# A change to a kernel

A Trainium2 kernel in raw Bass. Each change is traced through the code before it is run; then its result is given, and at the end why.

## The inputs

From the reference program:

~~~python
D_MODEL = 1024
BATCH = 1
SEQ = 512
DEPTH = 1
N_META = 16
BLOCK = 128
LEAD = BLOCK
FOX_HD = 64
FOX_HEADS = D_MODEL // FOX_HD
FOX_W = FOX_HEADS * FOX_HD
RET_HEADS = 4
RET_DK = D_MODEL // (2 * RET_HEADS)
RET_DV = 2 * RET_DK
RET_QK = RET_HEADS * RET_DK
RET_V = RET_HEADS * RET_DV
D_FF = ((8 * D_MODEL // 3 + 127) // 128) * 128
IN_SIZES = (FOX_W, FOX_W, FOX_W, FOX_HEADS, RET_QK, RET_QK, RET_V, RET_V, D_MODEL, D_MODEL)
N_IN = sum(IN_SIZES)
IN_SPLITS = [int(s) for s in np.cumsum(IN_SIZES)[:-1]]
EPS = 1e-6
GN_EPS = 1e-5
ROPE_BASE = 10000.0
FORGET_BIAS_INIT = 3.0
NEG = -1e30
_first_inputs = first_inputs
_narrow_inputs = first_inputs
CHUNK = 64
EPS_2 = 1e-5
N_BRANCH = 2
GMLP_BLOCK = 128
GMLP_WIDTH = 1024
GMLP_GROUPS = 8
GMLP_GDIM = GMLP_WIDTH // GMLP_GROUPS
SSM_INNER = 2 * D_MODEL
SSM_HEAD_DIM = 64
SSM_HEADS = SSM_INNER // SSM_HEAD_DIM
SSM_GROUPS = 4
SSM_HPG = SSM_HEADS // SSM_GROUPS
SSM_STATE = 128
SSM_CONV = 4
SSM_CHUNK = CHUNK
def setup_inputs(seed=0):
    out = dict(first_inputs(seed))
    for name, value in second_inputs(seed + 1).items():
        if name != "x":
            out[name + "_2"] = value
    for name, value in third_inputs(seed + 2).items():
        if name != "x":
            out[name + "_3"] = value
    return out
def setup_inputs(seed=0):
    import zlib
    import numpy as np
    out = dict(_drawn_inputs(seed))
    spreads = {}
    factors = {}
    for name, (base, spread) in spreads.items():
        noise = np.random.default_rng([zlib.crc32(name.encode()), seed]).standard_normal(out[name].shape)
        drawn = base * np.exp(spread * noise) if base else spread * noise
        out[name] = jnp.asarray(drawn.astype(out[name].dtype))
    for name, factor in factors.items():
        out[name] = (out[name] * factor).astype(out[name].dtype)
    return out
~~~

## The kernel

This version passes the check below. Parts that the changes do not touch are left out, as marked.

~~~python
from contextlib import ExitStack
import numpy as np
import concourse.bass as bass
from concourse import mybir
F32 = mybir.dt.float32
ALU = mybir.AluOpType
ACT = mybir.ActivationFunctionType
AX = mybir.AxisListType
P = 128
T = 512
META = 16
TM = T + META
HALF = TM // 2
NT = T // P
D = 1024
KD = D // P
# ... lines 17 to 29 left out
def cols(buf, start, width, rows=P, row0=0):
# ... lines 31 to 55 left out
    def wait(self, n=None):
        self.eng.wait_ge(*self.sem(self.n if n is None else n))
class Product:
    def __init__(self, stream, weights, kt, slots, columns, width, ksplit=1, depth=None):
        self.stream, self.kt, self.slots, self.columns, self.width, self.ksplit = stream, kt, slots, columns, width, ksplit
# ... lines 61 to 73 left out
    def slot(self, u):
        s = self.slot_of(u)
        return self.stream.ring[:, s * SLOT:s * SLOT + self.kt * self.width].rearrange("p (k n) -> p k n", n=self.width)
# ... lines 77 to 81 left out
        kt = min(self.kt, self.depth - k0)
        for c0, width, column in self.columns(k // self.ksplit):
# ... lines 84 to 93 left out
    def wait_full(self, pe, k):
        s = self.slot_of(k % WEIGHT_SLOTS)
        pe.wait_ge(self.stream.full[s], self.loads[s] + (k // WEIGHT_SLOTS + 1) * 16 * self.parts)
    def done(self, group):
        return self.stream.used, self.first + (group + 1) * self.ksplit
# ... lines 99 to 111 left out
        self.plans = []
        self.at = 0
    def run(self, eng, plan, ahead=True):
# ... lines 115 to 122 left out
class Kernel:
    def __init__(self, nc, ctx):
        self.nc, self.ctx = nc, ctx
        self.sems = Semaphores(nc, ctx, 146)
        self.own_act, self.own_dve, self.own_pool = (Own(ctx.enter_context(nc.semaphore(f"own_{name}"))) for name in ("act", "dve", "pool"))
        self.stream = WeightStream(nc, ctx)
        self.ps = ctx.enter_context(nc.psum_tensor("psum", [P, 8 * T], F32))
        self.ident, self.ones, self.head_ones, self.causal = (self.sb(ctx, name, P) for name in ("identity", "ones", "head_ones", "causal_mask"))
# ... lines 131 to 137 left out
    def bank(self, b, width=T, rows=P, at=0):
        return self.ps[0:rows, b * T + at:b * T + at + width]
    def wide(self, b, width, rows=P):
        return self.bank(b, rows=rows) if width == T else self.ps[0:rows, b * T:(b + 2) * T].rearrange("p (h n) -> p h n", n=T)[:, :, 0:HALF]
    def sb(self, ctx, name, width, rows=P):
        return ctx.enter_context(self.nc.sbuf_tensor(name, [rows, width], F32))
# ... lines 144 to 146 left out
    def __init__(self, K, X, U, gain, eps, made, width=T, bank=6):
        self.K, self.X, self.U, self.gain, self.eps, self.made, self.width, self.first_bank = K, X, U, gain, eps, made, width, bank
# ... lines 149 to 174 left out
        act.activation(self.u(c), self.x(c), ACT.Copy, scale=self.gain(c)).then_inc(self.unscaled.h, 1)
# ... lines 176 to 195 left out
        K, own = self.K, self.K.own_act.of(act)
        r = self.r() if self.width == T else split(self.r())
        act.wait_ge(*self.summed(1))
        own(act.activation(r, K.wide(self.first_bank, self.width), ACT.Ln, scale=1.0 / D, bias=K.eps[self.eps][:, :]))
# ... lines 200 to 214 left out
        act.activation(self.u(c), self.x(c), ACT.Copy, scale=self.gain(c)).then_inc(self.unscaled.h, 1)
# ... lines 216 to 235 left out
class DoubleNorm(ScaledNorm):
# ... lines 237 to 251 left out
        K = self.K
# ... lines 253 to 262 left out
        act.activation(self.u(c), self.x(c), ACT.Copy, scale=self.K.gains[:, c:c + 1]).then_inc(self.unscaled.h, 1)
# ... lines 264 to 275 left out
    def late_sum_pe(self, pe):
        for c in (KD - 2, KD - 1):
            pe.wait_ge(*self.squared(c + 1))
            first = self.sum_of(pe, 6, self.square(c), start=False, stop=c == KD - 1)
            second = self.sum_of(pe, 7, self.second_square(c), start=False, stop=c == KD - 1)
        first.then_inc(self.summed.h, 1)
        second.then_inc(self.summed.h, 1)
    def root_act(self, act):
        K, own, r, second = self.K, self.K.own_act.of(act), self.first_r, self.second_r
        act.wait_ge(*self.summed(1))
        own(act.activation(r, K.bank(6), ACT.Ln, scale=1.0 / D, bias=K.eps[self.eps][:, :]))
        own.wait()
        act.activation(second, r, ACT.Exp, scale=-1.0).then_inc(self.rooted.h, 1)
# ... lines 289 to 291 left out
        own(act.activation(second, second, ACT.Ln, scale=1.0 / D, bias=K.eps[self.second_eps][:, :]))
        own.wait()
        act.activation(second, second, ACT.Exp, scale=-0.5).then_inc(self.rooted.h, 1)
    def scale_dve(self, dve, done):
        K, own, first, second = self.K, self.K.own_dve.of(dve), self.first_r, self.second_r
# ... lines 297 to 306 left out
class FeedForward:
    BANK = {1: 6, 2: 0, 6: 1, 3: 2, 4: 3, 5: 4, 7: 5}
    UP_ORDER, DOWN_ORDER = (1, 2, 3, 6, 5, 7, 4), (1, 2, 6, 5, 7, 3, 4)
    def __init__(self, K, X, U, up, down, norm, width=T, conv=None, out=None):
        self.K, self.X, self.U, self.up, self.down, self.norm, self.width, self.conv, self.out = K, X, U, up, down, norm, width, conv, out
# ... lines 312 to 316 left out
        self.one, self.three, self.five, self.copied = (take(self.jobs) for _ in range(4))
# ... lines 318 to 324 left out
    def work(self, at, width=None):
        return self.K.work[:, at:at + (self.H if width is None else width)]
    def hidden(self, a, part=None):
        at = a * self.width
# ... lines 329 to 340 left out
        at = self.BANK[m] * T
# ... lines 342 to 348 left out
        K = self.K
# ... lines 350 to 366 left out
        K, own = self.K, self.K.own_pool.of(pool)
        n, pairs = self.weights_of(plan, k)
        at = plan.slot_of(k) * SLOT
# ... lines 370 to 406 left out
        K, norm, up = self.K, self.norm, self.up
# ... lines 408 to 425 left out
        K, up = self.K, plan is self.up
# ... lines 427 to 456 left out
        elif m in (2, 6):
            pe.wait_ge(*self.read_three(j))
        elif m in (5, 7):
# ... lines 460 to 467 left out
        kt, part = {1: (0, 0), 2: (1, 0), 3: (1, 1), 7: (0, 1)}[m]
# ... lines 469 to 480 left out
        kt, half = {1: (0, 0), 2: (1, 0), 3: (1, 1), 7: (0, 1)}[m]
# ... lines 482 to 515 left out
    def silu_act(self, act, g):
        gate = self.acc(0) if self.conv else self.work(self.c_at(g), self.width)
# ... lines 518 to 546 left out
        K, norm = self.K, self.norm
# ... lines 548 to 591 left out
        K, own = self.K, self.K.own_dve.of(dve)
# ... lines 593 to 600 left out
        before = [own(dve.tensor_scalar(acc[ct], raw[ct], weight[ct][0], vector(K, name_b)(channel[ct]), ALU.mult, ALU.add))
                  for ct in range(2)]
# ... lines 603 to 617 left out
        own, at, up = self.K.own_dve.of(dve), 2 * c * TM, self.up.groups
# ... lines 619 to 635 left out
        self.buf, self.width, self.top = buf, width, 0
    def put(self, width):
        at = self.top
        self.top += width
        assert self.top <= self.width, (self.top, self.width)
        return at
    def __call__(self, at, width, rows=slice(0, P)):
        return self.buf[rows, at:at + width]
    def blocks(self, at, count, stride, width, rows=slice(0, P)):
# ... lines 645 to 648 left out
    def two(self, first, second, count, stride, width, rows=slice(0, P)):
        return self.strided(first, (stride, count), (second - first, 2), (1, width), rows=rows)
def by(ap, n):
    return ap.rearrange("p (x n) -> p x n", n=n)
# ... lines 653 to 661 left out
        self.buf, self.pitch, self.start, self.stride, self.work, self.sums = buf, pitch, start, stride, work, sums
    def tile(self, c, part):
        at = self.start + c * self.stride + part * self.H
# ... lines 665 to 668 left out
        at = self.sums(i, p)
# ... lines 670 to 673 left out
        kt, part = {1: (0, 0), 2: (1, 0), 3: (1, 1), 7: (0, 1)}[m]
# ... lines 675 to 692 left out
class Sevens:
# ... lines 694 to 696 left out
    def __init__(self, K, plans, banks, sums_at, parts_at, made=None, after=None, by_token=()):
        self.K, self.banks, self.sums_at, self.parts_at, self.made = K, banks, sums_at, parts_at, made
        self.after, self.by_token = after, by_token
# ... lines 700 to 703 left out
        self.one, self.copied, self.three, self.read_three, self.five, self.read_five = (take(n) for _ in range(6))
# ... lines 705 to 707 left out
    def job(self, plan, c=0):
        return self.jobs.index((plan, c))
    def slot(self, plan, k):
        return self.slots.index((plan, k))
# ... lines 712 to 717 left out
    def bank(self, x):
        return by(self.K.bank(self.banks[x]), self.H)
# ... lines 720 to 725 left out
        plan, k = self.slots[n]
        return self.K.stream.used, plan.first + (2 * k + 2 if plan in self.by_token else k + 1)
    def sums_pool(self, pool, n, before_last=lambda: None):
        K, own = self.K, self.K.own_pool.of(pool)
        plan, k = self.slots[n]
        if plan in self.by_token:
            self.token_sums_pool(pool, n)
            return self.last_token_sums_pool(pool, n)
        at, pairs = plan.slot_of(k) * SLOT, plan.kt // 2
# ... lines 735 to 748 left out
        plan, k = self.slots[n]
# ... lines 750 to 756 left out
        plan, k = self.slots[n]
# ... lines 758 to 770 left out
        return sum(plan in self.by_token for plan, _ in self.slots[:n])
# ... lines 772 to 776 left out
        i, kt = {1: (0, 0), 2: (0, 1), 4: (1, 1), 7: (1, 0)}[m]
        return plan.slot((2 * k + i) % WEIGHT_SLOTS)[:, 2 * p + kt, 0:256]
    def token_job_pe(self, pe, j, source, ready):
        plan, c = self.jobs[j]
# ... lines 781 to 803 left out
        i, kt = {1: (0, 0), 2: (0, 1), 4: (1, 1), 7: (1, 0)}[m]
        return plan.slot(k % WEIGHT_SLOTS)[:, 2 * p + kt, i * P:(i + 1) * P]
    def job_pe(self, pe, j, source, ready, by_pair=False):
        K = self.K
        plan, c = self.jobs[j]
        if plan in self.by_token:
# ... lines 810 to 840 left out
    def done(self, j):
        plan, c = self.jobs[j]
        if plan in self.by_token:
            return plan.done(c) if c % 2 else self.halfway(c // 2 + 1)
        return plan.done(c)
# ... lines 846 to 919 left out
HALF_BANK = 256
# ... lines 921 to 926 left out
class FirstMixer:
    def __init__(self, K, d, tables, X, U, plans, scratch, norm):
        self.K, self.d, self.tables, self.X, self.U, self.plans, self.scratch, self.norm = K, d, tables, X, U, plans, scratch, norm
        self.V = lambda name: vector(K, name)
# ... lines 931 to 936 left out
        work, at = K.work, lambda start: lambda i, p: start + i * 2 * T + p * HALF_BANK
# ... lines 938 to 945 left out
        A = self.A = Arena(self.K.work, WORK)
# ... lines 947 to 954 left out
        self.km, self.sums, self.cm = A.put(FOX_PAIRS * 2 * META), A.put(TM), A.put(FOX_HEADS * META)
# ... lines 956 to 963 left out
        self.fz, self.fm, self.fa, self.one, self.cmask = (self.rv + i * TM for i in range(5))
# ... lines 965 to 976 left out
    def take_signals(self):
        K = self.K
        self.s = {name: K.sems.take(n) for name, n in dict(
# ... lines 980 to 982 left out
            k_done=4, squared=12, summed=12, rooted=12, tile_read=12, km_ready=16, u_ready=1, vm_made=2, vm_read=2,
# ... lines 984 to 987 left out
            k_turned=4, k_scaled=4, ret_scored=4, decayed=4, qx_ready=4, states=4, stated=4, ret_out=4, deviated=4, rooted_ret=4,
# ... lines 989 to 1029 left out
    def weights(self, sp, name):
        self.K.stream.run(sp, self.plans[name])
# ... lines 1032 to 1278 left out
    def weigh_heads_pe(self, pe, first):
# ... lines 1280 to 1284 left out
        for u in (first, first + 2):
            i = self.units()[u][2]
            for t in range(i + 1):
                for h in range(2):
                    last = pe.matmul(self.pair_bank(pair)[half(h), i * P:(i + 1) * P], A(self.v + t * D + (2 * pair + h) * 64, 64),
                                     A(self.pts[(u + h) % 4] + t * P, P), start=u % PAIR_UNITS == 0 and t == 0, stop=False,
                                     skip_group_check=True)
# ... lines 1292 to 1517 left out
    def scalar(self, act):
        K, A, S, V = self.K, self.A, self.s, self.V
# ... lines 1520 to 1643 left out
    def retention_act(self, act):
        K, A, S, V = self.K, self.A, self.s, self.V
# ... lines 1646 to 1661 left out
    def late_side_act(self, act, ends, slot):
        A, S, V, D = self.A, self.s, self.V, self.side
# ... lines 1664 to 1683 left out
    def vector(self, dve):
        K, A, S, V = self.K, self.A, self.s, self.V
# ... lines 1686 to 1854 left out
    def retention_dve(self, dve, own):
        K, A, S, V = self.K, self.A, self.s, self.V
# ... lines 1857 to 1860 left out
        for h in range(RET_HEADS):
# ... lines 1862 to 1868 left out
            for c in range(1, NT):
                own.wait()
                step = dve.scalar_tensor_tensor(out=R[c], in0=R[c - 1], scalar=A(self.zeta + RET_HEADS + h, 1),
# ... lines 1872 to 1905 left out
    def late_side_dve(self, dve, own, ends, slot):
        S, D = self.s, self.side
# ... lines 1908 to 1927 left out
    def outputs_dve(self, dve, own):
        A, S, D = self.A, self.s, self.outs
        dve.wait_ge(*S["ret_out"](RET_HEADS))
        dve.wait_ge(*S["gb_open"](8))
        D = self.side
# ... lines 1933 to 1959 left out
class SecondMixer:
# ... lines 1961 to 2052 left out
    def weights(self, sp, name):
        self.K.stream.run(sp, self.plans[name])
# ... lines 2055 to 2065 left out
    def done(self, place):
        name, c, plan = self.channel(place)
        return plan.done(c // 2) if c % 2 else self.s["first"](place // 2 + 1)
# ... lines 2069 to 2348 left out
    def scalar(self, act):
        K, A, S, V = self.K, self.A, self.s, self.V
# ... lines 2351 to 2387 left out
        D = self.dense
# ... lines 2389 to 2421 left out
    def gate_act(self, act, j, at, bias, name):
        plan, c = self.dense.jobs[j]
        act.wait_ge(*self.dense.read_all(j + 1))
        for t in (2 * c, 2 * c + 1):
            gate = self.A(at + t * T, T)
# ... lines 2427 to 2437 left out
    def begin_act(self, act, j):
        S = self.s
        act.wait_ge(*self.side.read_all(j + 1))
        for i in range(2):
            t = 2 * j + i
            act.activation(self.A(self.xs + t * T, T), self.raw(i), ACT.Identity, scale=self.V("ssm_conv_w_2")(3 * 24 + t),
                           bias=self.V("ssm_conv_b_2")(t)).then_inc(S["begun"].h, 1)
# ... lines 2445 to 2455 left out
    def gelu_act(self, act, j):
# ... lines 2457 to 2459 left out
        gate = A(at, 2 * T) if j < 4 else A.strided(at, (2 * D, 2), (1, T))
# ... lines 2461 to 2519 left out
    def vector(self, dve):
        K, A, S, V = self.K, self.A, self.s, self.V
# ... lines 2522 to 2646 left out
    def taps_dve(self, dve, own, j):
        for i in range(2):
# ... lines 2649 to 2651 left out
            for n in range(1, 4):
                step = dve.scalar_tensor_tensor(out=x[:, n:T], in0=raw[:, 0:T - n], scalar=self.V("ssm_conv_w_2")((3 - n) * 24 + t), in1=x[:, n:T],
# ... lines 2654 to 2659 left out
    def times_dve(self, dve, own):
# ... lines 2661 to 2664 left out
        dve.wait_ge(*self.plans["dt"].done(0))
# ... lines 2666 to 2692 left out
    def convolve_dve(self, dve, own, place):
# ... lines 2694 to 2696 left out
        dve.wait_ge(*self.done(place))
        own(dve.tensor_scalar(acc, bank, tap[0], self.V("ssm_conv_b_2")(t), ALU.mult, ALU.add))
        for n in range(1, 4):
            own.wait()
            step = dve.scalar_tensor_tensor(out=acc[:, n:T], in0=bank[:, 0:T - n], scalar=tap[n], in1=acc[:, n:T], op0=ALU.mult, op1=ALU.add)
# ... lines 2702 to 2760 left out
    def normalize_dve(self, dve, own, g):
# ... lines 2762 to 2769 left out
        dve.tensor_tensor(vn, vn, self.every_block(self.bias, g), ALU.add).then_inc(S["normed"].h, 1)
# ... lines 2771 to 2790 left out
NSA_HEADS = 8
NSA_GROUPS = 2
CMP_BLOCK = 32
CMP_STRIDE = 16
CMP = (T - CMP_BLOCK) // CMP_STRIDE + 1
CW = 32
BUCKETS = 32
BIAS_W = T
# ... lines 2799 to 2801 left out
KK = CMP_BLOCK // 2
GATE_W = 3 * NSA_HEADS
# ... lines 2804 to 2811 left out
class ThirdMixer:
    def __init__(self, K, d, tables, X, U, plans, scratch, norm):
# ... lines 2814 to 2818 left out
        norm.first_r = self.A(self.tmp, T)
    def places(self):
# ... lines 2821 to 2826 left out
        self.bias = A.put(7 * 2 * T)
        self.w1, self.kv2, self.win = self.bias, self.bias + 4096, self.bias + 5120
        self.ks = self.bias + NSA_HEADS * BIAS_W
        self.q = A.put(4 * T)
        self.vv = A.put(2 * T + HEAD)
        self.L, self.pt = A.put(3 * T), A.put(2 * T)
        self.lc, self.ptc = A.put(8 * CW), A.put(2 * P)
        self.kc, self.vbd = A.put(2 * CW), A.put(8 * HEAD)
# ... lines 2835 to 2841 stand in the diff
        self.tmp = A.put(T)
        self.q_raw, self.k_raw, self.kv_raw = self.mixed, self.mixed + 4 * T, self.r
        self.sq_q, self.sq_k = self.L, self.mixed + 6 * T
# ... lines 2845 to 2847 left out
        self.lcs = (self.lc, rest + 3 * T, rest + 3 * T + 8 * CW, self.tmp)
        self.f = [self.mixed + i * T for i in range(4)] + [self.L + i * T for i in range(5)] + [rest + i * T for i in range(4)]
        nsa_top = A.top
        A.top = self.bias + (-self.bias) % P
# ... lines 2852 to 2855 left out
        self.masks = self.tmp
# ... lines 2857 to 2859 left out
        self.be, self.ce = (self.low, self.lora), (self.starts, self.hid_k)
        self.g2 = self.k
        self.bn, self.cn = 0, 4 * T
    def take_signals(self):
        K = self.K
        self.s = {name: K.sems.take(n) for name, n in dict(
# ... lines 2866 to 2873 stand in the diff
            scored=64, scaled=64, probs=64, weighted=64, turned=64, copied=64, weighed=16, y_copied=4,
            c_scored=4, c_biased=4, c_probs=4, c_weighted=4, c_turned=4, c_copied=4, c_weighed=4, c_cleared=1).items()}
    def take_scan_signals(self):
        K = self.K
        self.z = {name: K.sems.take(n) for name, n in dict(
# ... lines 2879 to 2882 left out
            mean=4, squared=4, var=4, inverse=4, lifted=4, logged=2, gate=4, gate_copied=4,
            scaled=4, shifted=4, out=4, out_even=4).items()}
        self.made = K.sems.take(KD)
# ... lines 2886 to 2893 stand in the diff
        sp.dma_start(A(self.seen, 1), tb["cmp_seen"]).then_inc(S["const_a"].h, 16)
        for at, src in ((self.w2, d["cmp_w2_3"][0][0]), (self.w2 + HEAD, d["cmp_w2_3"][0][1])):
# ... lines 2896 to 2900 left out
        sp.dma_start(A(self.lora, T, half(0)), d["w2_3"][0]).then_inc(S["lora_landed"].h, 16)
        sp.dma_start(A(self.lora, T, half(1)), d["a2_3"][0]).then_inc(S["lora_landed"].h, 16)
# ... lines 2903 to 2909 stand in the diff
        self.weights(sp, "rwkv_in")
        sp.wait_ge(*S["y_copied"](4))
# ... lines 2912 to 2915 left out
        self.weights(sp, "w_out3")
    def weights(self, sp, name):
        self.K.stream.run(sp, self.plans[name])
    def gpsimd(self, pool):
# ... lines 2920 to 2922 left out
        pool.memset(A(self.lc, 8 * CW), 0.0)
        pool.memset(A(self.kc, 2 * CW), 0.0)
# ... lines 2925 to 2931 stand in the diff
            pool.wait_ge(*S["summed_w"](t + 1))
            pool.tensor_tensor(f["sg"], f["cl"], f["sg"], ALU.subtract).then_inc(S["ex_ready"].h, 1)
            pool.wait_ge(*S["kk_ready"](t + 1))
            pool.tensor_tensor(f["ma"], f["a"], f["kk"], ALU.mult).then_inc(S["ma_ready"].h, 1)
# ... lines 2936 to 2948 left out
    def feature_buffers(self, t):
        at = [self.A(x, T) for x in self.f]
        odd = t % 2
        return dict(sg=at[9 if odd else 0], a=at[10 if odd else 1], sq=at[11 if odd else 2], cl=at[12 if odd else 3],
                    kk=at[4], ma=at[5], k2=at[6], t1=at[7], e_pos=at[8])
    def chunks_of(self, t, which):
        return by(self.A(self.ar + which * 4 * T + t * T, T), CHUNK)
    def tensor(self, pe):
        S = self.s
        self.norm.early_sum_pe(pe)
        self.nsa_in_pe(pe)
# ... lines 2960 to 2969 stand in the diff
        self.rwkv_slot_pe(pe, 1)
        self.hidden_pe(pe)
        pe.wait_ge(*S["k_scaled"](1))
        for b in range(2):
            pe.wait_ge(*S["q_ready"](b + 1))
# ... lines 2975 to 2980 stand in the diff
        self.second_pe(pe)
        self.kk_sum_pe(pe, 0)
# ... lines 2983 to 2999 left out
    def nsa_in_pe(self, pe):
        K, A, S, U, plan = self.K, self.A, self.s, self.U, self.plans["nsa_in"]
# ... lines 3002 to 3024 left out
        for t in range(NT):
            for kt in range(KD):
                last = pe.matmul(K.bank(6 + t // 2, 256, P, (t % 2) * 256), U[:, kt * TM + t * P:kt * TM + (t + 1) * P],
                                 plan.slot(3)[:, kt, 0:256], start=kt == 0, stop=kt == KD - 1)
# ... lines 3029 to 3049 stand in the diff
    def rwkv_tile_pe(self, pe, n):
        K, S, plan = self.K, self.s, self.plans["rwkv_in"]
# ... lines 3052 to 3054 left out
        if n < 3:
            pe.wait_ge(*(S["q_squared"](4) if n < 2 else S["kv_copied"](2)))
# ... lines 3057 to 3061 left out
        last.then_inc(*((K.stream.used, 1) if ct else (S["rw_done"].h, 1)))
    def rwkv_done(self, n):
# ... lines 3064 to 3077 stand in the diff
        pe.wait_ge(*S["const_b"](16 * 6))
        pe.matmul(K.bank(2, HEAD, 2 * CMP), A(self.hid_k, 2 * CMP), A(self.w2, HEAD), start=True, stop=True)
        for g in range(NSA_GROUPS):
            last = pe.matmul(K.bank(2, HEAD, P, (1 + g) * HEAD), A(self.hid_v + g * P, P), A(self.w2 + HEAD, HEAD), start=True, stop=True)
        last.then_inc(S["second"].h, 1)
    def turn_kc_pe(self, pe):
        K, A, S = self.K, self.A, self.s
        pe.wait_ge(*S["kc_scaled"](1))
        pe.transpose(K.bank(2, 2 * CMP, P, 256), A(self.kx + HEAD, 2 * HEAD, slice(0, 2 * CMP)), K.ident[0:2 * CMP, 0:2 * CMP])\
            .then_inc(S["kc_turned"].h, 1)
    def lora_pe(self, pe, t):
        K, A, S = self.K, self.A, self.s
        f = self.lora + t * P
        if t == 0:
            pe.wait_ge(*S["low_ready"](1))
            pe.wait_ge(*S["lora_landed"](16 * 2))
            pe.wait_ge(*S["k_ready"](2))
# ... lines 3095 to 3098 left out
    def kk_sum_pe(self, pe, t):
        K, S = self.K, self.s
        pe.wait_ge(*S["kk_squared"](t + 1))
        if t == 0:
            pe.wait_ge(*S["kv_copied"](2))
# ... lines 3104 to 3106 left out
    def bonus_pe(self, pe, t):
        K, S = self.K, self.s
        pe.wait_ge(*S["t1_ready"](t + 1))
        if t == 0:
            pe.wait_ge(*S["activated"](2))
        elif t == 1:
            pe.wait_ge(*S["kc_ready"](2))
            pe.wait_ge(*S["vbd_ready"](8))
# ... lines 3115 to 3119 left out
    TILES = (3, 0, 2, 1)
# ... lines 3121 to 3128 left out
    def attention_pe(self, pe):
# ... lines 3130 to 3132 left out
        pe.wait_ge(*S["k_ready"](2))
        pe.wait_ge(*S["cleared"](1))
        pe.wait_ge(*S["kc_ready"](2))
        pe.wait_ge(*S["bonus_copied"](4))
        for s in range(n + 5):
            if s < n:
                i, _, j, g, br = units[s]
# ... lines 3140 to 3156 left out
    def weigh_four_pe(self, pe, units, four):
# ... lines 3158 to 3164 left out
        for tile in range(2):
            i, _, _, g, br = units[4 * four + tile]
            for t in range(i + 1):
                for u in (4 * four + tile, 4 * four + 2 + tile):
                    last = pe.matmul(self.y_half(i, g, units[u][2]), A(self.vv + t * 2 * P + br * P + g * HEAD, HEAD),
                                     A(self.pts[u % 5] + t * P, P), start=four % 8 == 0 and t == 0, stop=br == 1 and t == i,
                                     skip_group_check=True)
        last.then_inc(S["weighed"].h, 1)
    def compressed_pe(self, pe, x, part):
# ... lines 3174 to 3185 left out
        else:
            pe.wait_ge(*S["c_copied"](x + 1))
            for g in range(NSA_GROUPS):
                for j in range(4):
                    last = pe.matmul(self.y_half(i, g, j), A(self.vbd + g * 256 + j * HEAD, HEAD), A(self.ptc + g * P, P),
                                     start=False, stop=True, skip_group_check=True)
            last.then_inc(S["c_weighed"].h, 1)
    def scalar(self, act):
        K, A, S, V = self.K, self.A, self.s, self.V
        plan = self.plans["nsa_in"]
        self.norm.root_act(act)
        for i in range(2):
            act.wait_ge(*S["kv_scaled"](i + 1))
            for par in range(2):
                for g in range(NSA_GROUPS):
                    last = act.activation(A(self.kv2 + i * T + g * 256, 256, half(par)),
                                          A(self.kv_raw + i * T, T, half(g))[:, par:T:2], ACT.Copy)
        last.then_inc(S["kv_laid"].h, 1)
        for t in range(NT):
            act.wait_ge(*(S["q_done"](t + 1) if t < NT - 1 else plan.done(2)))
            act.activation(A(self.q_raw + t * T, T), K.bank(2 + t), ACT.Copy)
# ... lines 3207 to 3214 stand in the diff
                act.activation(A.blocks(self.vv + at, 2, 2 * P, P), bank[:, :, P:2 * P], ACT.Copy).then_inc(S["kv_copied"].h, 1)
        act.wait_ge(*S["q_means"](1))
# ... lines 3217 to 3224 stand in the diff
            act.wait_ge(*S["q_turned"](j + 1))
            act.activation(A(self.q + j * T, T), K.bank(j), ACT.Copy, scale=V("q_norm_g_3")(0)).then_inc(S["q_ready"].h, 1)
        act.wait_ge(*S["rw_ready"](2))
# ... lines 3228 to 3233 stand in the diff
            for g in range(NSA_GROUPS):
                last = act.activation(A(self.ks + (2 * g + b) * T, T, half(g)), K.bank(b)[half(g)], ACT.Copy,
# ... lines 3236 to 3245 stand in the diff
        self.rwkv_stay_act(act, 2)
        self.root_kk_act(act, 0)
        self.exps_act(act, 0)
        act.wait_ge(*S["kc_means"](1))
        act.activation(A(self.kms, 1, slice(0, 2 * CMP)), A(self.kms, 1, slice(0, 2 * CMP)), ACT.Sqrt).then_inc(S["kc_rooted"].h, 1)
# ... lines 3251 to 3255 left out
        act.wait_ge(*S["kc_turned"](1))
        for g in range(NSA_GROUPS):
            act.activation(A(self.kc + g * CW, CMP, half(g)), K.ps[half(g), 2 * T + 256 + g * CMP:2 * T + 256 + (g + 1) * CMP], ACT.Copy,
                           scale=A(self.ngain, 1, half(g))).then_inc(S["kc_ready"].h, 1)
# ... lines 3260 to 3283 left out
    def lora_act(self, act, t):
# ... lines 3285 to 3288 left out
        elif t == 1:
            act.wait_ge(*S["k_turned"](2))
# ... lines 3291 to 3294 left out
        act.activation(f["a"], K.bank(1), ACT.Sigmoid, bias=V("a0_3")(t)).then_inc(S["lora_read"].h, 1)
# ... lines 3296 to 3315 left out
    def bonus_act(self, act, t):
        S = self.s
        act.wait_ge(*S["bonus_summed"](t + 1))
        act.activation(self.A(self.bonus + t * T, T), self.K.bank(3 - t % 2), ACT.Copy).then_inc(S["bonus_copied"].h, 1)
    def attention_act(self, act):
# ... lines 3321 to 3323 left out
        for s in range(n + 3):
            if s >= 3:
# ... lines 3326 to 3330 left out
                act.activation(A(self.pts[u % 5], (i + 1) * P), K.bank(2 + u % 2, (i + 1) * P), ACT.Copy).then_inc(S["copied"].h, 1)
# ... lines 3332 to 3338 left out
            if s < n and step == 5:
                act.wait_ge(*S["c_biased"](x + 1))
                seen = by(A(self.lcs[x], 8 * CW), CW)[:, :, 0:8 * self.TILES[x] + 7]
                act.activation(seen, seen, ACT.Exp, scale=-SCALE).then_inc(S["c_probs"].h, 1)
            if s < n and step == 10:
# ... lines 3344 to 3346 left out
                act.activation(A(self.ptc, 2 * P), K.bank(6, 2 * P, P, 2 * P), ACT.Copy).then_inc(S["c_copied"].h, 1)
# ... lines 3348 to 3352 left out
    def copy_y_act(self, act, x):
# ... lines 3354 to 3357 left out
        act.activation(A.blocks(self.mixed + i * P, NT, T, P), by(K.bank(self.y_bank_of(i)), P), ACT.Copy).then_inc(S["y_copied"].h, 1)
    def vector(self, dve):
        K, A, S, V = self.K, self.A, self.s, self.V
# ... lines 3361 to 3370 left out
        for i in range(2):
            by_stride = A(self.kv2 + i * T, T).rearrange("p (g c b) -> p b g c", g=NSA_GROUPS, b=8)
            for a in range(2):
                pos = cols(K.vectors, K.column["cmp_pos_3"] + i * KK + a * 8, 8)
                dve.tensor_tensor(A(self.win + (i * KK + a * 8) * 2 * CMP, 8 * 2 * CMP).rearrange("p (b g c) -> p b g c", b=8, g=NSA_GROUPS),
                                  by_stride[:, :, :, a:a + CMP], pos.unsqueeze(2).unsqueeze(3).to_broadcast([P, 8, NSA_GROUPS, CMP]),
                                  ALU.add).then_inc(S["windows"].h, 1)
        self.norm.settle_dve(dve)
        for t in range(NT):
            dve.wait_ge(*S["q_squared"](t + 1))
# ... lines 3381 to 3384 left out
        dve.wait_ge(*S["kv_copied"](4))
        own(dve.tensor_reduce(A(self.ms + 32, 16), by(A(self.sq_k, 2 * T), HEAD), AX.X, ALU.add))
        own.wait()
        dve.tensor_scalar(A(self.ms + 32, 16), A(self.ms + 32, 16), 1.0 / HEAD, 1e-6, ALU.mult, ALU.add).then_inc(S["k_means"].h, 1)
# ... lines 3389 to 3396 left out
        dve.wait_ge(*S["k_rooted"](1))
# ... lines 3398 to 3400 left out
        dve.tensor_tensor(k_heads, k_heads, spread(A(self.ms + 32, 16), HEAD), ALU.mult).then_inc(S["k_scaled"].h, 1)
        self.rwkv_shift_dve(dve, 0)
        dve.wait_ge(*S["gates_read"](1))
        gate = A(self.gates, GATE_W)[:, 0:GATE_W:3]
        dve.tensor_scalar(gate, gate, A(self.seen, 1), None, ALU.mult).then_inc(S["gates_read"].h, 1)
# ... lines 3406 to 3427 left out
    def compressed_keys_dve(self, dve, own):
# ... lines 3429 to 3431 left out
        dve.wait_ge(*S["second"](1))
        own(dve.tensor_tensor(x, K.bank(2, HEAD, 2 * CMP), A(self.b2k, HEAD, rows), ALU.add))
        for g in range(NSA_GROUPS):
            for rep in range(4):
                part = slice(32 * rep, 32 * rep + 32)
                dve.tensor_tensor(A(self.vbd + g * 256 + rep * HEAD, HEAD, part), K.ps[part, 2 * T + (1 + g) * HEAD:2 * T + (2 + g) * HEAD],
                                  A(self.b2v, HEAD, part), ALU.add).then_inc(S["vbd_ready"].h, 1)
# ... lines 3439 to 3442 left out
        dve.tensor_scalar(ms, ms, 1.0 / HEAD, 1e-6, ALU.mult, ALU.add).then_inc(S["kc_means"].h, 1)
    def scale_compressed_dve(self, dve, own):
# ... lines 3445 to 3447 left out
        dve.wait_ge(*S["kc_rooted"](1))
# ... lines 3449 to 3485 left out
    def attention_dve(self, dve, own):
# ... lines 3487 to 3493 left out
        for s in range(n + 1):
            if s < n:
                i, _, j, g, br = units[s]
# ... lines 3497 to 3503 left out
            if s:
                u = s - 1
                i, _, j, g, br = units[u]
# ... lines 3507 to 3517 left out
    def compressed_scores_dve(self, dve, own, x):
        K, A, S = self.K, self.A, self.s
        i, seen = self.TILES[x], 8 * self.TILES[x] + 7
# ... lines 3521 to 3523 left out
        bias = by(A(self.bias, NSA_HEADS * BIAS_W), BIAS_W)[:, :, first:first + CMP_STRIDE * (seen - 1) + 1:CMP_STRIDE]
# ... lines 3525 to 3534 left out
    def compressed_share_dve(self, dve, own, x):
        A, S = self.A, self.s
        i, seen = self.TILES[x], 8 * self.TILES[x] + 7
# ... lines 3538 to 3593 left out
    def scan_pe(self, pe):
# ... lines 3595 to 3727 left out
        for t in N:
# ... lines 3729 to 3732 left out
            for h, c, e in self.pairs():
                at = (b + 1 + h) * T + c * P
                right = A.strided(self.v + t * T + (h * NT + c) * CHUNK, (self.an - self.v, 2), (1, CHUNK), rows=half(e))
                last = pe.matmul(K.ps[half(e), at:at + P], at_inv(t)(h * NT + c, e), right, start=True, stop=True,
                                 skip_group_check=True)
# ... lines 3738 to 3883 left out
    def scan_act(self, act):
# ... lines 3885 to 3887 left out
        def copy(dst, src, name):
            act.activation(dst, src, ACT.Copy).then_inc(Z[name].h, 1)
# ... lines 3890 to 3938 left out
        for t in N:
            act.wait_ge(*Z["gate"](t + 1))
# ... lines 3941 to 3956 left out
    def scan_dve(self, dve):
        K, A, S, Z, V = self.K, self.A, self.s, self.z, self.V
# ... lines 3959 to 4040 left out
        for ct in range(KD):
# ... lines 4042 to 4044 left out
            dve.wait_ge(*(Z["out_even"](ct // 2 + 1) if ct % 2 == 0 else plan.done(ct // 2)))
# ... lines 4046 to 4054 left out
def block(start, step=256, width=256):
    return lambda k: [(0, width, k * step + start)]
def pair(second):
    return lambda k: [(0, P, k * P), (P, P, k * P + second)]
def plan_weights(K, d):
    S, plans = K.stream, {}
    def add(name, weights, kt, slots, columns, width=256, ksplit=1, depth=None):
        plans[name] = Product(S, weights, kt, slots, columns, width, ksplit, depth)
# ... lines 4063 to 4069 left out
    add("ret_q", w, KD, 2, block(3088))
    add("ret_k", w, KD, 2, block(3600))
    add("ret_v", w, KD, 4, block(4112))
    late = dict(ret_g=(w, 5136), gate_a1=(w, 6160), w_o_fox=(d["w_o_fox"][0], 0), gate_b1=(w, 6160 + D))
    plans["late"] = MixedProduct(S, [(late[name][0], late[name][1] + c * 256) for name, c in LATE], KD)
    add("w_o_ret", d["w_o_ret"][0], KD, 4, block(0))
    add("w_out1", d["w_out"][0], KD, 4, block(0))
    add("ffn2_up", d["w_ffn2_in"][0], KD, KF, pair(FF))
    add("ffn2_down", d["w_ffn2_out"][0], KD, 3 * KD // 2, block(0), 256, 3, KF)
    w = d["w_in_2"][0]
    add("dt", w, KD, 1, block(9216, 0, SSM_HEADS), SSM_HEADS)
    add("bc", w, KD, 4, block(6144 + 2 * D))
    add("xs", w, KD, 8, block(6144))
    add("gmlp_u", w, KD, 4, block(2048))
    add("gmlp_v", w, KD, 4, block(3072))
    add("ssm_z", w, KD, 8, block(4096))
    add("gate_a2", w, KD, 4, block(0))
    add("w_proj_a", d["w_proj_a_2"][0], KD, 4, block(0))
    add("gate_b2", w, KD, 4, block(1024))
    add("w_proj_b", d["w_proj_b_2"][0], KD, 8, block(0), 256, 2)
    add("w_out2", d["w_out_2"][0], KD, 4, block(0))
# ... lines 4091 to 4097 stand in the diff
    add("ffn_down3", d["ffn_down_3"][0], KD, 3 * KD // 2, block(0), 256, 3, KF)
    return plans
def start_gains(K):
    return slice(K.column["norm_ffn1"], K.column["norm_ffn1"] + KD)
# ... lines 4102 to 4107 left out
def start_sync(sp, K, d, tables, X, up):
# ... lines 4109 to 4114 left out
    rest = slice(gains.stop, VECTOR_ROWS)
    sp.dma_start(K.vectors[:, rest], d["vectors"][:, rest]).then_inc(K.tables_landed.h, 16)
    for dst, name in ((K.ident, "ident"), (K.head_ones, "head_ones"), (K.causal, "causal")):
        sp.dma_start(dst[:, :], tables[name]).then_inc(K.tables_landed.h, 16)
def three_blocks_kernel(nc, d, tables, columns, scratch, sums, out):
    with ExitStack() as ctx:
# ... lines 4121 to 4125 left out
        V = lambda name: vector(K, name)
# ... lines 4127 to 4272 left out
~~~

## The check

Each version is built for the chip and then run in the instruction-level simulator with its race detector on. The run must end, and the outputs must be finite and agree with the reference within bounds. A version can fail by a data race, a semaphore race, a deadlock, NaN or inf, wrong values, a read of memory that it has not written, or a refusal by the build. The simulator fills memory that was never written with NaN and refuses most reads of bytes that still belong to an earlier tile.

## Change 1, to the kernel above

~~~diff
--- before.py
+++ after.py
@@ -2835,7 +2835,7 @@
         self.hid_k, self.hid_v = A.put(2 * CMP), A.put(8 * CW)
         self.w2, self.b2k, self.b2v = A.put(2 * HEAD), A.put(HEAD), A.put(HEAD)
         self.kx = A.put(3 * HEAD)
-        self.gates, self.gw, self.seen = A.put(NT * GATE_W), A.put(KD * GATE_W), A.put(1)
+        self.gates, self.gw, self.seen = A.put(NT * GATE_W), A.put(HALF_BANK + GATE_W), A.put(1)
         self.ms, self.kms, self.ngain = A.put(48), A.put(1), A.put(3)
         self.stat_min, self.stat_sum = A.put(64), A.put(64)
         self.tail, self.cmp_stat = A.put(8), A.put(24)
@@ -2866,8 +2866,8 @@
             const_a=16 * 4, const_b=16 * 6, bias_landed=16 * P // LINES, lora_landed=16 * 2, scan_landed=16,
             cleared=1, k_cleared=1, mix_weights=1,
             kv_laid=1, kv_scaled=2, windows=4, q_done=3, q_squared=4, q_means=1, q_rooted=1, q_scaled=4, q_turned=4, q_ready=4,
-            k_done=2, kv_copied=4, k_means=1, k_rooted=1, k_scaled=1, k_turned=2, k_ready=2, gates_done=1, gates_read=2,
-            hidden=2, activated=2, second=1, kc_means=1, kc_rooted=1, kc_scaled=1, kc_turned=1, kc_ready=2, vbd_ready=8,
+            k_done=2, kv_copied=4, k_means=1, k_rooted=1, k_scaled=1, k_turned=2, k_ready=2, gates_read=2,
+            hidden=1, hidden_copied=1, hidden_turned=1, activated=2, second=1, kc_means=1, kc_rooted=1, kc_scaled=1, kc_turned=1, kc_ready=2, vbd_ready=8,
             rw_done=14, rw_stay=14, rw_ready=14,
             low_ready=2, lora_done=4, lora_read=4, kk_squared=4, kk_summed=4, kk_rooted=4, summed_w=4, ex_ready=4, exps=4,
             kk_ready=4, ma_ready=4, r_ready=4, features=4, t1_ready=4, bonus_summed=4, bonus_copied=4, bonus_ready=4,
@@ -2886,8 +2886,8 @@
     def early_sync(self, sp):
         A, S, d, tb = self.A, self.s, self.d, self.tables
         sp.wait_ge(*self.norm.made(KD))
-        sp.dma_start(by(A(self.gw, KD * GATE_W), GATE_W),
-                       d["w_in_3"][0].rearrange("(k p) n -> p k n", p=P)[:, :, 1280:1280 + GATE_W]).then_inc(S["const_a"].h, 16)
+        sp.dma_start(A(self.gw, HALF_BANK + GATE_W), d["w_in_3"][0][(KD - 1) * P:KD * P, 1024:1024 + HALF_BANK + GATE_W])\
+            .then_inc(S["const_a"].h, 16)
         for i in range(2):
             sp.dma_start(by(A(self.w1 + i * KK * P, KK * P), P), d["cmp_w1_3"][0][i].rearrange("(k p) m -> p k m", p=P))\
                 .then_inc(S["const_a"].h, 16)
@@ -2903,7 +2903,8 @@
     def sync(self, sp):
         A, S, Z, d, tb = self.A, self.s, self.z, self.d, self.tables
         self.weights(sp, "nsa_in")
-        sp.wait_ge(*S["hidden"](2))
+        self.weights(sp, "nsa_last")
+        sp.wait_ge(*S["hidden"](1))
         for p in range(0, P, LINES):
             shifted = bass.AP(self.scratch.tensor, P - 1 - p, [[2 * T - 1, LINES], [2 * T * LINES, NSA_HEADS], [1, BIAS_W]])
             sp.dma_start(by(A(self.bias, NSA_HEADS * BIAS_W, slice(p, p + LINES)), BIAS_W), shifted).then_inc(S["bias_landed"].h, 16)
@@ -2925,7 +2926,7 @@
         pool.memset(A(self.hid_v, 8 * CW), 0.0)
         pool.memset(A(self.vv + 2 * T, HEAD), 0.0)
         pool.memset(A(self.vbd, 8 * HEAD), 0.0).then_inc(S["cleared"].h, 1)
-        pool.wait_ge(*S["hidden"](2))
+        pool.wait_ge(*S["hidden"](1))
         pool.memset(A(self.ks, 4 * T), 0.0).then_inc(S["k_cleared"].h, 1)
         for t in range(RWKV_TILES):
             f = self.feature_buffers(t)
@@ -2960,10 +2961,8 @@
         self.rwkv_slot_pe(pe, 0)
         for j in range(4):
             pe.wait_ge(*S["q_scaled"](4))
-            if j < 2:
-                pe.wait_ge(*S["kv_copied"](4))
-            elif j == 2:
-                pe.wait_ge(*S["gates_read"](1))
+            pe.wait_ge(*S["kv_copied"](4))
+            pe.wait_ge(*S["gates_read"](1))
             for t in range(NT):
                 last = pe.transpose(self.K.bank(j, P, P, t * P), self.A(self.sq_q + t * T + j * P, P), self.K.ident[:, :])
             last.then_inc(S["q_turned"].h, 1)
@@ -2975,6 +2974,7 @@
             for t in range(NT):
                 last = pe.transpose(self.K.bank(b, P, P, t * P), self.A(self.k_raw + t * 2 * P + b * P, P), self.K.ident[:, :])
             last.then_inc(S["k_turned"].h, 1)
+        self.turn_hidden_pe(pe)
         self.rwkv_tile_pe(pe, 4)
         self.lora_pe(pe, 0)
         self.rwkv_tile_pe(pe, 5)
@@ -3029,21 +3029,20 @@
             if t == 1:
                 last.then_inc(S["k_done"].h, 1)
         last.then_inc(K.stream.used, 1)
-        plan.wait_full(pe, 4)
+        plan, width = self.plans["nsa_last"], HALF_BANK + GATE_W
+        plan.wait_full(pe, 0)
         pe.wait_ge(*S["kv_laid"](1))
-        pe.wait_ge(*S["q_squared"](1))
         pe.wait_ge(*S["const_a"](16 * 4))
         for t in range(NT):
+            if t > 1:
+                pe.wait_ge(*S["q_squared"](t - 1))
             for kt in range(KD):
-                token_tile = U[:, kt * TM + t * P:kt * TM + (t + 1) * P]
-                last = pe.matmul(K.bank(t // 2, 256, P, (t % 2) * 256), token_tile, plan.slot(4)[:, kt, 0:256],
-                                 start=kt == 0, stop=kt == KD - 1)
-                gate = pe.matmul(K.bank(2, GATE_W, P, t * GATE_W), token_tile, A(self.gw + kt * GATE_W, GATE_W),
+                weights = plan.slot(0)[:, kt, 0:width] if kt < KD - 1 else A(self.gw, width)
+                last = pe.matmul(K.bank(t, width), U[:, kt * TM + t * P:kt * TM + (t + 1) * P], weights,
                                  start=kt == 0, stop=kt == KD - 1)
             if t == 1:
                 last.then_inc(S["k_done"].h, 1)
         last.then_inc(K.stream.used, 1)
-        gate.then_inc(S["gates_done"].h, 1)
     def rwkv_slot_pe(self, pe, k):
         for n in (2 * k, 2 * k + 1):
             self.rwkv_tile_pe(pe, n)
@@ -3064,14 +3063,22 @@
         return self.plans["rwkv_in"].done(n // 2) if n % 2 else self.s["rw_done"](n // 2 + 1)
     def hidden_pe(self, pe):
         K, A, S = self.K, self.A, self.s
+        pe.wait_ge(*S["windows"](4))
+        pe.wait_ge(*S["q_ready"](4))
+        for kk in range(KK):
+            for i in range(2):
+                last = pe.matmul(K.bank(3, P)[self.by_window(i)], A(self.win + (i * KK + kk) * 2 * CMP, 2 * CMP),
+                                 A(self.w1 + (i * KK + kk) * P, P), start=kk == 0, stop=kk == KK - 1, skip_group_check=True)
+        last.then_inc(S["hidden"].h, 1)
+    def by_window(self, i):
+        return slice(64 * i, 64 * i + 2 * CMP)
+    def turn_hidden_pe(self, pe):
+        K, A, S = self.K, self.A, self.s
+        pe.wait_ge(*S["hidden_copied"](1))
         for i in range(2):
-            pe.wait_ge(*S["windows"](2 * i + 2))
-            if i == 0:
-                pe.wait_ge(*S["q_ready"](4))
-            for kk in range(KK):
-                last = pe.matmul(K.bank(3, 2 * CMP, P, i * 2 * CMP), A(self.w1 + (i * KK + kk) * P, P),
-                                 A(self.win + (i * KK + kk) * 2 * CMP, 2 * CMP), start=kk == 0, stop=kk == KK - 1)
-            last.then_inc(S["hidden"].h, 1)
+            rows = self.by_window(i)
+            last = pe.transpose(K.bank(3, 2 * CMP, P, (2 + i) * P), A(self.tmp, P, rows), K.ident[rows, rows])
+        last.then_inc(S["hidden_turned"].h, 1)
     def second_pe(self, pe):
         K, A, S = self.K, self.A, self.s
         pe.wait_ge(*S["activated"](2))
@@ -3207,8 +3214,8 @@
             act.activation(A(self.sq_q + t * T, T), K.bank(2 + t), ACT.Square).then_inc(S["q_squared"].h, 1)
         for br in range(2):
             for b in range(2):
-                bank = by(K.bank((6 if br == 0 else 0) + b), 256)
-                act.wait_ge(*(S["k_done"](br + 1) if b == 0 else plan.done(3 + br)))
+                bank = by(K.ps[:, 2 * b * T:(2 * b + 2) * T], T) if br else by(K.bank(6 + b), 256)
+                act.wait_ge(*(S["k_done"](br + 1) if b == 0 else self.plans["nsa_last"].done(0) if br else plan.done(3)))
                 at = b * 4 * P + br * P
                 act.activation(A.blocks(self.k_raw + at, 2, 2 * P, P), bank[:, :, 0:P], ACT.Copy)
                 act.activation(A.blocks(self.sq_k + at, 2, 2 * P, P), bank[:, :, 0:P], ACT.Square)
@@ -3217,8 +3224,8 @@
         act.activation(A(self.ms, 32), A(self.ms, 32), ACT.Sqrt).then_inc(S["q_rooted"].h, 1)
         act.wait_ge(*S["k_means"](1))
         act.activation(A(self.ms + 32, 16), A(self.ms + 32, 16), ACT.Sqrt).then_inc(S["k_rooted"].h, 1)
-        act.wait_ge(*S["gates_done"](1))
-        act.activation(A(self.gates, NT * GATE_W), K.bank(2, NT * GATE_W), ACT.Sigmoid).then_inc(S["gates_read"].h, 1)
+        act.activation(by(A(self.gates, NT * GATE_W), GATE_W), by(K.ps[:, 0:NT * T], T)[:, :, HALF_BANK:HALF_BANK + GATE_W],
+                       ACT.Sigmoid).then_inc(S["gates_read"].h, 1)
         act.wait_ge(*S["mix_weights"](1))
         self.rwkv_stay_act(act, 0)
         for j in range(4):
@@ -3228,6 +3235,11 @@
         act.activation(A(self.low, T, half(0)), A(self.low, T, half(0)), ACT.Tanh).then_inc(S["low_ready"].h, 1)
         act.activation(A(self.glow, T), A(self.glow, T), ACT.Sigmoid).then_inc(S["low_ready"].h, 1)
         self.rwkv_stay_act(act, 1)
+        act.wait_ge(*S["hidden"](1))
+        for i in range(2):
+            rows = self.by_window(i)
+            last = act.activation(A(self.tmp, P, rows), K.bank(3, P)[rows], ACT.Copy)
+        last.then_inc(S["hidden_copied"].h, 1)
         for b in range(2):
             act.wait_ge(*S["k_cleared"](1))
             act.wait_ge(*S["k_turned"](b + 1))
@@ -3236,10 +3248,10 @@
                                       scale=A(self.ngain + 1 + b, 1, half(g)))
             last.then_inc(S["k_ready"].h, 1)
         act.wait_ge(*S["cleared"](1))
-        act.wait_ge(*S["hidden"](2))
-        act.activation(A(self.hid_k, 2 * CMP), K.bank(3, 2 * CMP), ACT.Gelu_apprx_tanh, bias=V("cmp_b1_3")(0)).then_inc(S["activated"].h, 1)
+        act.wait_ge(*S["hidden_turned"](1))
+        act.activation(A(self.hid_k, 2 * CMP), K.bank(3, 2 * CMP, P, 2 * P), ACT.Gelu_apprx_tanh, bias=V("cmp_b1_3")(0)).then_inc(S["activated"].h, 1)
         act.activation(by(A(self.hid_v, 8 * CW), CW)[:, :, 0:CMP].rearrange("p (g x) n -> p g x n", g=NSA_GROUPS),
-                       by(K.bank(3, 2 * CMP, P, 2 * CMP), CMP).unsqueeze(2).to_broadcast([P, NSA_GROUPS, 4, CMP]),
+                       by(K.bank(3, 2 * CMP, P, 3 * P), CMP).unsqueeze(2).to_broadcast([P, NSA_GROUPS, 4, CMP]),
                        ACT.Gelu_apprx_tanh, bias=V("cmp_b1_3")(1)).then_inc(S["activated"].h, 1)
         self.square_kk_act(act, 0)
         self.lora_act(act, 0)
@@ -4091,7 +4103,8 @@
     add("ffn_up2", d["ffn_w_up_2"][0], KD, KF, pair(FF))
     add("ffn_down2", d["ffn_w_down_2"][0], KD, 3 * KD // 2, block(0), 256, 3, KF)
     w = d["w_in_3"][0]
-    add("nsa_in", w, KD, 5, lambda k: [(0, 256, (512, 0, 256, 768, 1024)[k])])
+    add("nsa_in", w, KD, 4, lambda k: [(0, 256, (512, 0, 256, 768)[k])])
+    add("nsa_last", w, KD - 1, 1, block(1024, 0, HALF_BANK + GATE_W), HALF_BANK + GATE_W)
     add("rwkv_in", w, KD, RWKV_IN // 2, lambda k: [(P * i, P, 1304 + P * RWKV_ORDER[2 * k + i]) for i in range(2)])
     add("w_out3", d["w_out_3"][0], KD, 4, block(0))
     add("ffn_up3", d["ffn_up_3"][0], KD, KF, lambda k: [(0, P, k * P + FF), (P, P, k * P)])
~~~

### Trace

1. Hunks in order.
- `places`: `gw` goes from 192 to 280 floats (`HALF_BANK + GATE_W`).
- Signals: `gates_done` removed; `hidden` 2→1; `hidden_copied`, `hidden_turned` added.
- `early_sync`: `gw` loads rows 896:1024, columns 1024:1304, on `const_a`.
- `sync`: streams `nsa_last`; waits `hidden(1)`.
- `gpsimd`: waits `hidden(1)`.
- `tensor`: every q transpose waits `kv_copied(4)` and `gates_read(1)`; `turn_hidden_pe` inserted.
- `nsa_in_pe`: last product is 280 wide into bank t.
- `hidden_pe`: operands swapped, output on bank 3 partitions 0:62 and 64:126; new transposes from `tmp`.
- `scalar`: br=1 reads banks 2b, 2b+1; gate sigmoid reads columns 256:280 of banks 0–3; bank 3 is copied to `tmp`; the gelus read columns 256 and 384.
- Plans: `nsa_in` has 4 slots; `nsa_last` has kt=7, width 280.

2. Space. A 256-wide, kt=8 plan needs 2048 floats a slot; `nsa_last` needs 7·280 = 1960, which fits. The arena grows by 88 floats, 352 bytes a partition; `WORK` and the total are left out. Semaphores: one name dropped, two added, against `Semaphores(nc, ctx, 146)`; the way `take` spends that budget is left out.

3. Weights. Columns 1024:1280 are the old fifth slot and 1280:1304 the gates. K tiles 0–6 come from `plan.slot(0)`, tile 7 from `gw`, rows 896:1024. `const_a` keeps its DMA count and `const_a(64)` still precedes the matmuls. With ksplit 1, `nsa_last.done(0)` is `first + 1`, met by `last.then_inc(K.stream.used, 1)`. The lines that derive `depth` from kt and slice the weight rows are left out.

4. Is bank t free for the last product? Width 280 ≤ 512. Banks 0 and 1: `kv_laid(1)` as before. t=2 waits `q_squared(1)`, the increment on the Square of `K.bank(2 + 0)`. t=3 waits `q_squared(2)` for bank 3. The Copy of the same bank precedes that Square on ScalarE, whose queue the Trainium skill ("PSUM — Partial Sum Buffer") gives as strict FIFO. The q squares wait on `q_done` and `plan.done(2)`, earlier on PE, so no cycle forms.

5. Reads for br=1. b=0: `K.ps[:, 0:2T]` by T gives [P,2,512], tokens 0 and 1, columns 0:128 and 128:256, after `k_done(2)` on the last t=1 matmul. PE meanwhile writes banks 2 and 3 only. b=1: banks 2 and 3 after `nsa_last.done(0)`. The token order matches the old (t//2, t%2) layout. The expression parses as b==0 → `k_done`, else br → `nsa_last`, else `plan.done(3)`.

6. Removed `gates_done`. The sigmoid follows the b=1 wait on `nsa_last.done(0)`, the increment on the last matmul of all four banks. The output [P,4,24] keeps `t * GATE_W`. The q transposes into banks 0–3 all wait for `gates_read(1)`. The sigmoid follows `k_rooted`, fed by DVE after `kv_copied(4)`. None of these needs `q_turned`, and it precedes `rwkv_stay_act(act, 0)`, so the wait can be met.

7. Other writers of banks 0–3 before the gate read? `rwkv_slot_pe(pe, 0)` runs before the transposes. Its guards are `q_squared(4)` for n<2 and `kv_copied(2)` for n=2, pointing to the q banks 4, 5 and to bank 6. The bank line is left out.

8. `hidden_pe` accumulation. CMP = 480/16+1 = 31, so M = 62. lhsT `win` is [128,62], rhs `w1` is [128,128], output [62,128], the transpose of the old result. i=0 writes partitions 0:62, quadrants 0–1; i=1 writes 64:126, quadrants 2–3. Trip kk=0: both `start=True`. The same skill page limits a start's clearing to the bank in the quadrants written, so the interleaved groups do not clear each other. Trips 1–15 add. Output start 64 is a legal column tile. Bank 3's earlier reader is covered by `q_ready(4)`. `hidden` now rises once, after all reads of `w1` and `win`, so the bias DMA and `ks` memset remain guarded.

9. Deadlock? PE: hidden, k transposes (`k_scaled`, `q_ready`), then `hidden_copied(1)`. ACT: `rwkv_stay_act(act, 1)` depends on rwkv tiles that precede `hidden_pe`; then `hidden(1)`, the copies, `k_turned`, `hidden_turned(1)`. `k_turned` needs `k_scaled` from DVE, which follows `k_rooted` only. The chain is acyclic.

10. Transposes. Input `tmp` [62,128] at partition 0 or 64, identity `ident[rows, rows]` at the same start; output [128,62] at columns 256:318 and 384:446. `hidden_copied(1)` orders them after the ACT reads of columns 0:128. The gelus read the same columns after `hidden_turned(1)`; hidden units are back on partitions, so the `cmp_b1_3` bias fits. Bank 3's next writer, `bonus_pe` t=0, waits `activated(2)`.

11. Row tiles. The stationary and moving operands of i=0 start at partition 0 with K=62; those of i=1 start at 64. These are different row tiles, issued back to back with no wait between them. Both write bank 3 over all 128 partitions, so the same bank and the same four quadrants. The same skill page states that different row tiles may not access one bank at once, that software must synchronise them, and that two such writes into one bank × quadrant were measured to raise the collision error. Disjoint columns do not help. Row-tiled matmuls overlap on the array. The two halves in the printed lines of the scan code pair row e with output partitions e, which avoids this; the new transposes do not. No line in `turn_hidden_pe` closes it: this is a PSUM bank conflict on every run.

12. `tmp`. It is `norm.first_r`, written by ACT in `root_act` and read by DVE in norm code. `norm.settle_dve` precedes the q work on DVE whose signals ACT waits on (`q_means`, `k_means`) before the copy. The transposes read only the rows just written, 0:62 and 64:126, columns 0:128. Later uses are `lcs[3]` and `masks`; `lcs[3]` has width 256 and is partly filled by `seen`, and where it is cleared (`c_cleared`) is left out. If that clearing falls near the PE reads, a race or stale values are possible, but the printed lines do not show it.

13. Weighing. The semaphore counts, layouts and accumulation groups hold. The riskiest printed access is the pair of transposes in step 11: two row tiles into bank 3 with nothing between them. It does not depend on schedule and ranks above the possible `tmp` reuse and the unseen semaphore budget. The forecast is a PSUM bank conflict, with a pass as the alternative should the check treat PE queue order as sufficient.

Verdict before the run: it fails with a data race (chance of passing: 42 in 100).

### Result

The version failed with a data race.

~~~text
PsumBankConflict: PSUM bank conflict (core 0): PE WRITE(psum) and the earlier PE WRITE(psum) both use PSUM bank 3, partitions 0-31, and nothing orders them: the earlier instruction is PE instruction #6931 and engine PE is only synchronized with PE instructions through #6922. PSUM collision: two Tensor Engine matmuls from different row tiles (stationary operands at SBUF partitions 0 and 64, tiling mode 64x128) write the same PSUM bank quadrant (partitions 0-127 and 0-127) without ordering. The PE array runs different row tiles of one tiling mode concurrently; on trn2 this is NRT error 1004 (PSUM_COLLISION) at 4 or more fp32 columns per matmul and silently wrong sums at 1-2 columns.
Prior Instruction I-12103 :  PE Matmult wait:S[stage_signal_20]>=33 out=[dt.float32@psum_set+1792:[[4096, 128], [1, 62]]] in=[dt.float32@identity_set:[[128, 62], [1, 62]], dt.float32@work_set+32715:[[35200, 62], [1, 128]]] start_tensor_calc=True stop_tensor_calc=True is_transpose=True tile_size=(64, 128) tile_position=(0, 0) 
Current Instruction I-12104 :  PE Matmult out=[dt.float32@psum_set+1920:[[4096, 128], [1, 62]]] in=[dt.float32@identity_set+8256:[[128, 62], [1, 62]], dt.float32@work_set+2285515:[[35200, 62], [1, 128]]] start_tensor_calc=True stop_tensor_calc=True is_transpose=True tile_size=(64, 128) tile_position=(64, 0)  update:S[stage_signal_21]++1
~~~

## Trying a fix

Step 11 found it. I-12103 and I-12104 are the i=0 and i=1 transposes of `turn_hidden_pe`, at tile positions (0, 0) and (64, 0), both into bank 3. A PE wait on the first one's completion must separate them, so `hidden_turned` has to count each transpose.

~~~diff
--- before.py
+++ after.py
@@ -2868,5 +2868,5 @@
             kv_laid=1, kv_scaled=2, windows=4, q_done=3, q_squared=4, q_means=1, q_rooted=1, q_scaled=4, q_turned=4, q_ready=4,
             k_done=2, kv_copied=4, k_means=1, k_rooted=1, k_scaled=1, k_turned=2, k_ready=2, gates_read=2,
-            hidden=1, hidden_copied=1, hidden_turned=1, activated=2, second=1, kc_means=1, kc_rooted=1, kc_scaled=1, kc_turned=1, kc_ready=2, vbd_ready=8,
+            hidden=1, hidden_copied=1, hidden_turned=2, activated=2, second=1, kc_means=1, kc_rooted=1, kc_scaled=1, kc_turned=1, kc_ready=2, vbd_ready=8,
             rw_done=14, rw_stay=14, rw_ready=14,
             low_ready=2, lora_done=4, lora_read=4, kk_squared=4, kk_summed=4, kk_rooted=4, summed_w=4, ex_ready=4, exps=4,
@@ -3078,6 +3078,8 @@
         for i in range(2):
             rows = self.by_window(i)
-            last = pe.transpose(K.bank(3, 2 * CMP, P, (2 + i) * P), A(self.tmp, P, rows), K.ident[rows, rows])
-        last.then_inc(S["hidden_turned"].h, 1)
+            if i:
+                pe.wait_ge(*S["hidden_turned"](i))
+            pe.transpose(K.bank(3, 2 * CMP, P, (2 + i) * P), A(self.tmp, P, rows), K.ident[rows, rows])\
+                .then_inc(S["hidden_turned"].h, 1)
     def second_pe(self, pe):
         K, A, S = self.K, self.A, self.s
@@ -3249,5 +3251,5 @@
             last.then_inc(S["k_ready"].h, 1)
         act.wait_ge(*S["cleared"](1))
-        act.wait_ge(*S["hidden_turned"](1))
+        act.wait_ge(*S["hidden_turned"](2))
         act.activation(A(self.hid_k, 2 * CMP), K.bank(3, 2 * CMP, P, 2 * P), ACT.Gelu_apprx_tanh, bias=V("cmp_b1_3")(0)).then_inc(S["activated"].h, 1)
         act.activation(by(A(self.hid_v, 8 * CW), CW)[:, :, 0:CMP].rearrange("p (g x) n -> p g x n", g=NSA_GROUPS),
~~~

The second transpose now starts only after the first has completed, and ScalarE waits for both before either gelu. The new PE wait depends only on an earlier PE instruction, so it adds no cycle. The declared total for `hidden_turned` rises to 2 and matches its two increments. What remains is a fault that the first one hid: the reuse of `tmp` beside left-out code, or a semaphore count. Neither shows in the printed lines, so a pass is likely. Chance of passing: 82 in 100.

The patched version passed the check.

The run confirms that a completed first transpose before the second satisfies the check, though the patched version was not run on a chip. The patch cures the fault: the `hidden_turned` wait orders the two writes to the shared bank. It gives up only the overlap of these two transposes and keeps the rest of the change. The forecast's remark on `tmp` guessed at left-out lines. The try says that a PE wait must separate the transposes. The wait is one way; outputs in different banks would also keep the two row tiles apart.

## Why change 1 failed

The rule comes from the Trainium skill ("PSUM — Partial Sum Buffer"): different row tiles may not write one bank and quadrant at once, whatever the columns, and software must keep them apart. The products of `hidden_pe` contract over all 128 partitions before and after the change; the two row tiles come from the new transposes, which read 62 partitions from 0 and 62 from 64. A chip would be harmed too: 62 fp32 columns lie above the 4-column threshold at which the page reports error 1004.

The trace in hindsight. Step 11 decided it, and its cause holds. Step 12's remark that `lcs[3]` is "partly filled by `seen`" holds: `TILES[3]` is 1, so `seen` covers 15 of the 32 columns of each head. Steps 2, 3, 7, 9, 10 and 12 rested in part on left-out lines, step 7 guessing the rwkv banks. Step 7 also gives `rwkv_slot_pe(pe, 0)` a guard that is not its own: that call runs tiles 0 and 1 only, and the `kv_copied(2)` wait for n=2 belongs to slot 1. Step 9's "follows `k_rooted` only" and step 10's naming of bank 3's next writer cannot be read from the printed lines. Both versions were built and run, which settles the doubts about space and semaphores for them. The patched version keeps the `tmp` staging and `nsa_last` unchanged, so the check finds no fault there. Step 13's alternative, that queue order might satisfy the check, is refuted.

To carry over. When a change issues back-to-back matmuls or transposes whose SBUF operands start at different partition offsets such as 0 and 64, check whether their outputs share a PSUM bank and quadrant; disjoint columns and PE queue order do not separate row tiles of one tiling mode.
